# Attention, convolution and product-key expert block, followed by two looped layers

A Trainium2 kernel in raw Bass, and a series of changes to it. Each change is traced through the code, then its result is given.

Each engine runs its own instruction stream in one block, and explicit semaphores order the streams. SP streams weight units through the four-slot ring `wring` and adaptive-norm tiles through a five-slot ring, while ACT, DVE and Pool split operands into high and low parts for three-product matmuls on the PE. Projections land in the two PSUM banks of `pj`; attention, norm sums, expert queries and scores use the six banks of `aux`, and ACT or DVE copies them out. For the experts, DVE picks the best keys, Pool gathers the chosen rows into 14 pair slots, and the PE sums them through diagonal weights. A `Fori` loop then runs two further layers on the same buffers, with counts scaled by the loop index.

## The inputs

The reference program's inputs, by name, type and shape:

~~~text
x: float32 [1, 256, 1024]
c: float32 [1, 1024]
norm1_w: float32 [1024]
norm2_w: float32 [1024]
w_ada: float32 [1024, 6144]
b_ada: float32 [6144]
w_in: float32 [1024, 3656]
q_norm_w: float32 [64]
k_norm_w: float32 [64]
conv_w: float32 [3, 512]
conv_b: float32 [512]
attn_out_norm_w: float32 [512]
conv_out_norm_w: float32 [512]
w_out: float32 [1024, 1024]
peer_wq: float32 [1024, 2048]
peer_subkeys: float32 [8, 2, 128, 128]
peer_u: float32 [16384, 1024]
peer_v: float32 [16384, 1024]
w_in_2: float32 [2, 1024, 4864]
b_in_2: float32 [2, 4864]
attn_sinks_2: float32 [2, 8]
gmlp_ln_g_2: float32 [2, 512]
gmlp_ln_b_2: float32 [2, 512]
w_spatial_2: float32 [2, 4, 128, 128]
b_spatial_2: float32 [2, 4, 128]
w_branch_attn_2: float32 [2, 512, 1024]
w_branch_gmlp_2: float32 [2, 512, 1024]
w_out_2: float32 [2, 1024, 1024]
b_out_2: float32 [2, 1024]
ln_g_2: float32 [2, 1024]
ln_b_2: float32 [2, 1024]
~~~

## The kernel

This version passes the check below. Parts that the changes do not touch are left out, as marked.

~~~python
from collections import namedtuple
from contextlib import ExitStack
import concourse.bass as bass
from concourse import mybir
ALU = mybir.AluOpType
ACT = mybir.ActivationFunctionType
AX = mybir.AxisListType.X
F32 = mybir.dt.float32
F32R = mybir.dt.float32r
I32 = mybir.dt.int32
U32 = mybir.dt.uint32
P = 128
T = 256
NT = T // P
D = 1024
KC = D // P
HEADS, DH = 8, 64
HC = HEADS * DH // P
TOPK = 64
IDX_SCALE = (64 ** -0.5) * (8 ** -0.5)
ATT_SCALE = DH ** -0.5
EXPERT_HEADS, KEYS, PICKS = 8, 128, 16
LAYERS = 2
ALPHA = (2 * LAYERS) ** 0.25
RMS_EPS, LN_EPS = 1e-6, 1e-5
LOW = -3.0e38
MASKED = -1.0e30
RING = 4
PRING = 4
WUNIT = KC * 256
WPIECE = KC * P
ADA_RING = 5
UNIT_0_AFTER = 12
ADA_TILES = 6 * D // P
SLOTS, LOW_SLOTS = 14, 6
PAIRS = SLOTS - LOW_SLOTS
AHEAD = 2
EXPERTS = 4
N1W, N2W, B_ADA, CONV_W, CONV_B, ATT_W, CNV_W, Q_W, K_W, COLS = 0, 8, 16, 64, 76, 80, 84, 88, 89, 90
BQ, BK, BUG, BZG, BZA, BGA, BGG, BOUT, LNG, LNB, LCOLS = 0, 4, 5, 9, 13, 17, 25, 33, 41, 49, 57
RV, RVG, RSP, LROWS = 0, 128, 640, 1152
def halves(name, n=512, chunks=KC, width=256):
    return [(name, at, min(width, n - at), chunks) for at in range(0, n, width)]
# ... lines 44 to 47 left out
MIX_UNITS = len(UNITS_1)
def queries_of(h):
    return ("wq", h * 2 * KEYS, 2 * KEYS, KC)
def keys_of(h):
    return ("sub", h * 2 * KEYS, 4 * KEYS, 1)
# ... lines 53 to 57 left out
Piece = namedtuple("Piece", "unit column chunks place")
def pieces(units):
    out, place = [], 0
    for n, (name, at, width, chunks) in enumerate(units):
        for j in range(width // P):
            out.append(Piece(n, j * P, chunks, place))
            place += 1
        place += name == "idx"
    return out, -(-place // PRING) * PRING
ADA_AFTER = {3: range(16, 21), 6: (21, 22), 7: (23, 24), 8: (25, 26), 9: (27, 28), 18: range(29, 40), 22: range(40, 48)}
PIECES_1, SPAN_1 = pieces(UNITS_1[:MIX_UNITS])
PIECES_2, SPAN_2 = pieces(UNITS_2)
LO_1 = "d" * 4 + "p" * 17 + "d" * 16
HI_2 = "paap" + "a" * 10 + "pa" * 4 + "a" * 40
LO_2 = "p" + "d" * 37 + "p" * 20 + "d" * 4
assert len(LO_1) == len(PIECES_1) and len(LO_2) == len(PIECES_2)
def ada_column(n):
    return n if n >= 2 * KC else n // 2 + (KC if n % 2 == 0 else 0)
def starts(units):
    at = [0]
    for _, _, width, chunks in units:
        at.append(at[-1] + width * chunks)
    return at
AT_1, AT_2 = starts(UNITS_1), starts(UNITS_2)
GROUP = 4
LAYER_STEPS = 32
# ... lines 84 to 93 left out
LAST_PICK = NT * EXPERT_HEADS * PICKS - 1
LOW_PICKS = LAST_PICK // SLOTS * SLOTS
assert LAST_PICK % SLOTS < PAIRS
GROUPS_BEFORE = [0]
for g in range(NT * EXPERT_HEADS):
    GROUPS_BEFORE.append(GROUPS_BEFORE[-1] + len(groups_of(g)))
def head1(h):
    return 2 * (h % 4) + h // 4
class Chain:
    def __init__(self, eng, sem, spare=None):
        self.eng, self.sem, self.base, self.n, self.spare = eng, sem, 0, 0, spare
    def mark(self, ins):
        self.n += 1
        ins.then_inc(self.sem, 1)
    def wait(self, back=0):
        self.eng.wait_ge(self.sem, self.base + self.n - back)
        if self.spare is not None:
            self.eng.sem_inc(self.spare)
    def link(self, ins):
        self.mark(ins)
        self.wait()
    def enter(self, i, per):
        self.start = self.base + self.n
        self.base, self.n, self.per = i * per + self.start, 0, per
    def leave(self, trips):
        assert self.n == self.per, (self.n, self.per)
        self.base, self.n, self.spare = self.start + trips * self.per, 0, None
def build(nc, a, out):
    ctx = ExitStack()
    with ctx:
        def sb(name, shape, dt=F32):
            return ctx.enter_context(nc.sbuf_tensor(name, shape, dt))
        def sem(name):
            return ctx.enter_context(nc.semaphore(name))
        wring = sb("wring", [P, RING, WUNIT])
        with ExitStack() as rounded_parts:
            whi, wlo = [rounded_parts.enter_context(nc.sbuf_tensor(n, [P, PRING, WPIECE], F32R)) for n in ("whi", "wlo")]
            xh, xl = [rounded_parts.enter_context(nc.sbuf_tensor(n, [P, KC, T], F32R)) for n in ("xh", "xl")]
# ... lines 132 to 158 left out
        class Area:
            def __init__(self, ap, at=0):
                self.ap, self.at = ap, at
            def take(self, n):
                self.at += n
                assert self.at <= self.ap.shape[1]
                return self.ap[:, self.at - n:self.at]
        r1 = Area(flat)
        ada = r1.take(ADA_RING * D).rearrange("p (s d) -> p s d", s=ADA_RING)
        cbc = r1.take(D)
        sq = r1.take(KC * T).rearrange("p (c t) -> p c t", t=T)
        p_buf = [r1.take(HEADS * P), r1.take(HEADS * T)]
        pt_buf = [r1.take(HEADS * P), r1.take(HEADS * T)]
        cc = r1.take(HC * T).rearrange("p (c t) -> p c t", t=T)
        ytok = r1.take(NT * 512).rearrange("p (n f) -> p n f", n=NT)
        w1 = Area(work[:, :])
        iqT = w1.take(HC * T).rearrange("p (c t) -> p c t", t=T)
        ikT = w1.take(T)
        iw = w1.take(NT * HEADS).rearrange("p (n h) -> p n h", n=NT)
        qn = w1.take(HC * T).rearrange("p (c t) -> p c t", t=T)
        kn = w1.take(HC * T).rearrange("p (c t) -> p c t", t=T)
        v1 = w1.take(NT * 512).rearrange("p (n f) -> p n f", n=NT)
        score = [w1.take(P), w1.take(T)]
        left = [w1.take(P), w1.take(T)]
        keep = [w1.take(P), w1.take(T)]
# ... lines 184 to 203 left out
        negtop = w3.take(1)
        gate = [w3.take(PICKS) for _ in range(EXPERTS)]
        gate_sum = [w3.take(1) for _ in range(EXPERTS)]
        gate_inv = [w3.take(1) for _ in range(EXPERTS)]
        dots = [w3.take(PICKS) for _ in range(2)]
        act_dots = [w3.take(PICKS) for _ in range(2)]
        weight = [w3.take(PICKS) for _ in range(2)]
        assert w3.at <= 4096
        count16 = sb("count16", [P, PICKS], I32)
        def pair(n):
            k = n % SLOTS
            return rows[:, k, :] if k < PAIRS else low_pairs[:, k - PAIRS, :]
        r4 = Area(flat)
        qT = r4.take(HC * T).rearrange("p (c t) -> p c t", t=T)
        kT = r4.take(T)
        v2 = r4.take(NT * P).rearrange("p (n f) -> p n f", n=NT)
        vg = r4.take(NT * 512).rearrange("p (n f) -> p n f", n=NT)
        p2 = r4.take(HEADS * (P + T))
        p2_buf = [p2[:, 0:HEADS * P], p2[:, HEADS * P:]]
# ... lines 223 to 239 left out
        def full(ap):
            return ap.bitcast(F32)
        pj = ctx.enter_context(nc.psum_tensor("pj", [P, 2, 512], F32))
        aux = ctx.enter_context(nc.psum_tensor("aux", [P, 6, 512], F32))
        peer_sum = [aux[:, 2 + 2 * t:4 + 2 * t, :].rearrange("p b n -> p (b n)") for t in range(NT)]
        h2_tok = [pj[:, :, :].rearrange("p b n -> p (b n)"), aux[:, 0:2, :].rearrange("p b n -> p (b n)")]
        x_loaded, c_loaded, cols_loaded, par_loaded = sem("x_loaded"), sem("c_loaded"), sem("cols_loaded"), sem("par_loaded")
        w_loaded = [sem(f"w_loaded{s}") for s in range(RING)]
        ada_loaded = [sem(f"ada_loaded{s}") for s in range(ADA_RING)]
        ada_used = sem("ada_used")
        pool_chain, dve_chain, act_chain = sem("pool_chain"), sem("dve_chain"), sem("act_chain")
        pool_spare, dve_spare, sp_spare = sem("pool_spare"), sem("dve_spare"), sem("sp_spare")
        const_ready = sem("const_ready")
        c_silu = sem("c_silu")
        squares = sem("squares")
        sums = sem("sums")
        h_weighted, rstd_ready, mod_ready = sem("h_weighted"), sem("rstd_ready"), sem("mod_ready")
        std_ready = sem("std_ready")
        h_ready = sem("h_ready")
        h_scaled = sem("h_scaled")
# ... lines 260 to 271 left out
        def at(l, per, k):
            return k if l is None else l * per + k
# ... lines 274 to 309 left out
        def chunk_out(m, l=None, width=T):
            b, j, _, _ = (SEATS_1 if l is None else SEATS_2)[m]
            return pj[:, b % 2, j * T:j * T + width]
        def chunk_wait(eng, m, l=None):
            if l is None:
                eng.wait_ge(proj, SEATS_1[m][3])
            else:
                eng.wait_ge(proj, l * M2 + (M1 + SEATS_2[m][3]))
# ... lines 318 to 346 left out
        def w_wait(eng, n, l=None):
            if l is None:
                eng.wait_ge(w_loaded[n % RING], 16 * (n // RING + 1))
            else:
                eng.wait_ge(w_loaded[(N1 + n) % RING], l * (16 * N2 // RING) + 16 * ((N1 + n) // RING + 1))
        def w_slot(n, l=None):
            _, _, width, chunks = (UNITS_1 if l is None else UNITS_2)[n]
            s = n % RING if l is None else (N1 + n) % RING
            return wring[:, s, 0:chunks * width].rearrange("p (k n) -> p k n", n=width)
        def parts(n, l=None):
            piece = (PIECES_1 if l is None else PIECES_2)[n]
            return [z[:, piece.place % PRING, 0:piece.chunks * P].rearrange("p (k n) -> p k n", n=P) for z in (whi, wlo)]
        def part_pairs(n):
            def at_(k, l):
                s = (PIECES_1 if l is None else PIECES_2)[n].place % PRING
                return [z[:, s:s + 2, k * P:(k + 1) * P] for z in (whi, wlo)]
            return at_
        def piece_of_unit(n, l=None):
            piece = (PIECES_1 if l is None else PIECES_2)[n]
            return w_slot(piece.unit, l)[:, :, piece.column:piece.column + P]
# ... lines 367 to 399 left out
        def last_piece(u, plan):
            return max(n for n, z in enumerate(plan) if z.unit == u)
        def q1(h, t):
            return qn[64 * (h // 4):64 * (h // 4) + 64, h % 4, t * P:(t + 1) * P]
        def k1(h, s):
            return kn[64 * (h // 4):64 * (h // 4) + 64, h % 4, 0:s]
        def q2(h, t):
            return qT[64 * (h // 4):64 * (h // 4) + 64, h % 4, t * P:(t + 1) * P]
        def k2(h, s):
            return kT[64 * (h // 4):64 * (h // 4) + 64, 0:s]
        def probs(buf, t, h):
            s = (t + 1) * P
            return buf[t][:, h * s:(h + 1) * s]
        def probs_T(buf, t, s):
            return buf[t][:, s * HEADS * P:(s + 1) * HEADS * P].rearrange("p (h q) -> p h q", q=P)
        def logit_bank(t, h):
            return aux[:, h // 4, (h % 4) * P:(h % 4 + 1) * P] if t == 0 else \
                aux[:, 2 + h // 2, (h % 2) * T:(h % 2 + 1) * T]
        block = ctx.enter_context(nc.Block())
        @block.sync
        def _(sp):
            sp.dma_start(xT[:, :, :], a["xT"].rearrange("c p t -> p c t")).then_inc(x_loaded, 16)
            def load_ada(n):
                if n >= ADA_RING:
                    sp.wait_ge(ada_used, n - ADA_RING + 1)
                sp.dma_start(ada[:, n % ADA_RING, :], a["w_ada"][ada_column(n)]).then_inc(ada_loaded[n % ADA_RING], 16)
            def load_unit(n):
                sp.dma_start(wring[:, n % RING, 0:AT_1[n + 1] - AT_1[n]], a["w1"][:, AT_1[n]:AT_1[n + 1]]).then_inc(w_loaded[n % RING], 16)
            for n in range(2 * KC):
                load_ada(n)
                if n == UNIT_0_AFTER - 1:
                    load_unit(0)
            for n, (name, at, width, chunks) in enumerate(UNITS_1):
                if n >= RING:
                    was = n - RING
                    if was < MIX_UNITS:
                        split_wait(sp, last_piece(was, PIECES_1))
                        if UNITS_1[was][0] == "idx":
                            sp.wait_ge(proj, DONE_1[last_piece(was, PIECES_1)] + 1)
                    elif UNITS_1[was][0] == "wq":
                        sp.wait_ge(queries, UNITS_1[was][1] // P + 2)
                    else:
                        sp.wait_ge(expert_scores, UNITS_1[was][1] // (2 * KEYS) + 2)
                if n:
                    load_unit(n)
                for k in ADA_AFTER.get(n, ()):
                    load_ada(k)
            sp.wait_ge(queries, 2 * EXPERT_HEADS)
            sp.wait_ge(expert_scores, EXPERT_HEADS)
            with sp.Fori(0, LAYERS) as l:
                for n, (name, at, width, chunks) in enumerate(UNITS_2):
                    slot = (N1 + n) % RING
                    if n == 1:
                        sp.wait_ge(pair_loaded[LAST_PICK % SLOTS], 16 * (LAST_PICK // SLOTS + 1))
                        sp.sem_inc(sp_spare)
                    if n >= RING:
                        last = last_piece(n - RING, PIECES_2)
                        if last and PIECES_2[last - 1].unit == n - RING and LO_2[last - 1] != LO_2[last]:
                            split_wait(sp, last - 1, l)
                            sp.sem_inc(sp_spare)
                        split_wait(sp, last, l)
                    else:
                        k = last_piece(n - RING + N2, PIECES_2)
                        who = LO_2[k]
                        sp.wait_ge(w_lo[who], l * LO_2.count(who) + (LO_1.count(who) - LO_2[k + 1:].count(who)))
                    sp.dma_start(wring[:, slot, 0:width * chunks],
                                 a["w2"][bass.ds(l, 1), :, AT_2[n]:AT_2[n + 1]].rearrange("o p n -> (o p) n")).then_inc(w_loaded[slot], 16)
            sp.wait_ge(x_ready, KC * (1 + LAYERS))
            sp.dma_start(out.rearrange("c p t -> p c t"), xT[:, :, :]).then_inc(stored, 16)
            sp.wait_ge(stored, 16)
        @block.gpsimd
        def _(pool):
            chain = Chain(pool, pool_chain)
            spare = pool_spare
            pool.memset(eps[:, 0:1], RMS_EPS).then_inc(const_ready, 1)
            pool.memset(eps[:, 1:2], LN_EPS).then_inc(const_ready, 1)
            pool.memset(ones[:, :], 1.0).then_inc(const_ready, 1)
            pool.memset(mean[:, :], 1.0 / D).then_inc(const_ready, 1)
            chain.link(pool.memset(ident[:, :], 0.0))
# ... lines 479 to 488 left out
            for c in range(KC):
                pool.wait_ge(h_weighted, c + 1)
                pool.tensor_tensor(hT[:, c, :], hT[:, c, :], rstd[:, :], ALU.mult).then_inc(h_scaled, 1)
            for n in range(4, 12):
                split_lo(pool, "p", n)
# ... lines 494 to 502 left out
                               pattern=[[0, LAYERS * 4], [1, P]], channel_multiplier=-1).then_inc(const_ready, 1)
            base = 4 + 2 + 4 + 4 + NT
            for c in range(HC):
                pool.wait_ge(taken_act, base + 4 + c + 1)
                pool.tensor_tensor(u[:, c, 2:], u[:, c, 2:], cc[:, c, :], ALU.mult).then_inc(u_ready, 1)
            for g in range(NT * EXPERT_HEADS):
                pool.wait_ge(routed, g + 1)
                for j in range(PICKS):
                    n = g * PICKS + j
                    if n >= SLOTS:
                        pool.wait_ge(pair_used, n - SLOTS + 1)
                    pool.indirect_dma_start(
                        out=pair(n), out_offset=None, in_=a["peer_uv"],
                        in_offset=bass.IndirectOffsetOnAxis(ap=expert[g % EXPERTS][:, j:j + 1], axis=0)) \
                        .then_inc(pair_loaded[n % SLOTS], 16)
            pool.iota(distance, pattern=[[-1, T]], base=P, channel_multiplier=1).then_inc(bias_iota, 1)
            pool.wait_ge(bias_lin, HEADS)
            chain.link(pool.affine_select(out=bias8[:, :, :], in_=bias8[:, :, :], compare_op=ALU.is_ge, fill=MASKED,
                                          base=P, pattern=[[0, HEADS], [-1, T]], channel_multiplier=1))
# ... lines 522 to 524 left out
            with pool.Fori(0, LAYERS) as l:
# ... lines 526 to 528 left out
                pool.wait_ge(x_ready, l * KC + KC)
                pool.wait_ge(taken_dve, l * D2 + D1)
                pool.sem_inc(spare)
                for c in range(KC):
# ... lines 533 to 539 left out
        def _(act):
            chain = Chain(act, act_chain)
            act.dma_start(cbc, a["c"].partition_broadcast(P).rearrange("p o d -> p (o d)")).then_inc(c_loaded, 16)
            act.dma_start(cols[:, :], a["cols"]).then_inc(cols_loaded, 16)
            act.wait_ge(c_loaded, 16)
            nc.scalar.activation(cbc, cbc, ACT.Silu).then_inc(c_silu, 1)
            act.wait_ge(x_loaded, 16)
            for c in range(KC):
                nc.scalar.activation(sq[:, c, :], xT[:, c, :], ACT.Square).then_inc(squares, 1)
            act.wait_ge(cols_loaded, 16)
            for c in range(KC):
                nc.scalar.activation(hT[:, c, :], xT[:, c, :], ACT.Copy, scale=cols[:, N1W + c:N1W + c + 1]).then_inc(h_weighted, 1)
            act.wait_ge(const_ready, 2)
            act.wait_ge(sums, 1)
            nc.scalar.activation(rstd[:, :], aux[:, 0, 0:T], ACT.Sqrt, bias=eps[:, 0:1], scale=1.0 / D).then_inc(std_ready, 1)
            rounded = [0]
            def round_to(n, l=None):
                for k in range(rounded[0], n):
                    if l is None or HI_2[k] == "a":
                        split_hi(act, k, l)
                rounded[0] = n
# ... lines 561 to 574 left out
            def take(dst, func=ACT.Copy, l=None, width=T, sq_to=None, **kw):
                m = taken[0]
                taken[0] += 1
                chunk_wait(act, m, l)
                if sq_to is not None:
                    nc.scalar.activation(sq_to, chunk_out(m, l, width), ACT.Square).then_inc(qk_sq, 1)
                nc.scalar.activation(dst, chunk_out(m, l, width), func, **kw).then_inc(taken_act, 1)
# ... lines 582 to 600 left out
            def qk_root(n):
                for b in range(2):
                    act.wait_ge(qk_sum, 2 * n + b + 1)
                    nc.scalar.activation(sq[:, 4 * n + 2 * b:4 * n + 2 * b + 2, :].rearrange("p c t -> p (c t)"),
                                         aux[:, 2 * n + b, :], ACT.Sqrt, bias=eps[:, 0:1], scale=1.0 / DH).then_inc(qk_std, 1)
# ... lines 606 to 614 left out
            def exps(s, buf, t, l=None):
                act.wait_ge(s["negmax"], at(l, NT, t + 1))
                for h in range(HEADS):
                    nc.scalar.activation(probs(buf, t, h), probs(buf, t, h), ACT.Exp, bias=smax[:, t, h:h + 1],
                                         accum_out=ssum[:, t, h:h + 1]).then_inc(s["probs"], 1)
# ... lines 620 to 639 left out
            for c in range(HC):
                act.wait_ge(conv_y, c + 1)
                nc.scalar.activation(sq[:, c, :], cc[:, c, :], ACT.Square).then_inc(conv_sq, 1)
            for t in range(NT):
                act.wait_ge(att1["y_sq"], t + 1)
                nc.scalar.activation(ystat[:, t, 1:2], ystat[:, t, 0:1], ACT.Sqrt, bias=eps[:, 0:1], scale=1.0 / 512) \
                    .then_inc(att1["y_std"], 1)
            act.wait_ge(conv_sum, 1)
            nc.scalar.activation(rstd[:, :], aux[:, 4, 0:T], ACT.Sqrt, bias=eps[:, 0:1], scale=1.0 / 512).then_inc(conv_std, 1)
            for t in range(NT):
                ts = slice(t * P, (t + 1) * P)
                act.wait_ge(att1["y_turned"], t + 1)
                for c in range(HC):
                    nc.scalar.activation(yaT[:, c, ts], aux[:, 2 + t, c * P:(c + 1) * P], ACT.Copy,
                                         scale=cols[:, ATT_W + c:ATT_W + c + 1]).then_inc(att1["y_done"], 1)
                act.wait_ge(att1["y_done"], (t + 1) * HC)
                nc.scalar.copy(xh[:, 0:HC, ts], yaT[:, :, ts]).then_inc(mix_hi, 1)
            for c in range(HC):
                act.wait_ge(conv_done, c + 1)
                nc.scalar.copy(xh[:, HC + c, :], cc[:, c, :]).then_inc(mix_hi, 1)
            halves_ = [slice(t * P, (t + 1) * P) for t in range(NT)]
            for c in range(KC - 1):
                act.wait_ge(taken_dve, c + 1)
                nc.scalar.activation(sq[:, c, :], xT[:, c, :], ACT.Square).then_inc(squares, 1)
                if c in (1, 3):
                    round_to(c + 34)
            act.wait_ge(early_added, 1)
            nc.scalar.activation(sq[:, KC - 1, 0:P], xT[:, KC - 1, 0:P], ACT.Square).then_inc(squares, 1)
            act.wait_ge(taken_dve, KC)
            nc.scalar.activation(sq[:, KC - 1, P:T], xT[:, KC - 1, P:T], ACT.Square).then_inc(squares, 1)
            for t, ts in enumerate(halves_):
                act.wait_ge(sums, 2 + t)
                nc.scalar.activation(rstd[:, ts], aux[:, 2 + t, 0:P], ACT.Sqrt, bias=eps[:, 0:1], scale=1.0 / D).then_inc(std_ready, 1)
            def shift(t):
                for c in range(KC):
                    act.wait_ge(h_scaled, (1 + t) * KC + c + 1)
                    h = hT[:, c, halves_[t]]
                    nc.scalar.activation(h, h, ACT.Identity, bias=mod[:, 3 * KC + c:3 * KC + c + 1]).then_inc(h_ready, 1)
            def score_query(h):
                ts = slice(P if h == 0 else 0, T)
                for s in range(2):
                    act.wait_ge(queries, 2 * h + s + 1)
                    if h >= 2:
                        act.wait_ge(expert_scores, h - 1)
                    nc.scalar.copy(pq[:, h % 2, s, ts], aux[:, 4 + s, ts]).then_inc(queries_out, 1)
            def score_out(h):
                act.wait_ge(expert_scores, h + 1)
                first = 1 if h == 0 else 0
                nc.scalar.copy(s_all[:, h + first * EXPERT_HEADS::EXPERT_HEADS, :],
                               aux[:, h % 2, first * 2 * KEYS:].rearrange("p (n k) -> p n k", k=2 * KEYS)).then_inc(scores_out, 1)
# ... lines 690 to 693 left out
            act.wait_ge(early_scores, 1)
            nc.scalar.copy(s_all[:, 0, :], aux[:, 0, 0:2 * KEYS]).then_inc(early_scores_out, 1)
            shift(1)
            def gate_exps(g):
                act.wait_ge(routed, g + 1)
                nc.scalar.activation(gate[g % EXPERTS], top, ACT.Exp, bias=negtop, accum_out=gate_sum[g % EXPERTS]).then_inc(gate_exp, 1)
            for h in range(AHEAD + 1):
                score_query(h)
# ... lines 702 to 704 left out
            for g in range(NT * EXPERT_HEADS):
                for k, (first, size) in enumerate(groups_of(g)):
# ... lines 707 to 710 left out
                    for j in range(first, first + size):
                        if g:
                            act.wait_ge(pair_used, (g - 1) * PICKS + j + 1)
                        nc.scalar.activation(diag[:, j, :], ident[:, :], ACT.Copy, scale=weight[g % 2][:, j:j + 1]).then_inc(diag_ready, 1)
                    h = g + AHEAD + 1
                    if h < EXPERT_HEADS and k == 1:
# ... lines 717 to 726 left out
            def input_hi(l):
                for c in range(KC):
                    act.wait_ge(x_ready, l * KC + (c + 1))
                    nc.scalar.copy(xh[:, c, :], xT[:, c, :]).then_inc(xh_ready, 1)
# ... lines 731 to 733 left out
                def col(n):
                    return lcol[:, bass.ds(l, 1), n:n + 1].rearrange("p o n -> p (o n)")
# ... lines 736 to 812 left out
        def _(pe):
# ... lines 814 to 822 left out
            def by_parts(o, w, x, start=True, stop=True):
                mm(o, w[0], x[0], start=start, stop=False)
                mm(o, w[0], x[1], start=False, stop=False)
                return mm(o, w[1], x[0], start=False, stop=stop)
            def input_parts(ready, count, at=0):
                seen = set()
                def chunk_parts(k):
                    if k not in seen:
                        pe.wait_ge(ready, count(k))
                        seen.add(k)
                    return xh[:, at + k, :], xl[:, at + k, :]
                return chunk_parts
            def whole(x, n, l=None, between=None, done=1):
                for _ in range(n):
                    hi, lo = parts(next_pieces(1, l), l)
                    chunks = hi.shape[1]
                    m = chunk[0]
                    chunk[0] += 1
                    bank_free(pe, m, l)
                    for k in range(chunks):
                        ins = by_parts(chunk_out(m, l), (hi[:, k, :], lo[:, k, :]), x(k), k == 0, k == chunks - 1)
                        if between:
                            between(k)
                    ins.then_inc(proj, done)
# ... lines 847 to 890 left out
            def qk_sums(n):
                pe.wait_ge(qk_sq, 4 * n + 4)
                pe.wait_ge(idx_relu, 2 + 2 * n)
                for b in range(2):
                    mm(aux[:, 2 * n + b, :], blk[:, :], sq[:, 4 * n + 2 * b:4 * n + 2 * b + 2, :].rearrange("p c t -> p (c t)"),
                       start=True, stop=True).then_inc(qk_sum, 1)
            qk_sums(0)
            token_major(h_in)
# ... lines 899 to 922 left out
            def turn_y(s, y, l=None):
                for t in range(NT):
                    pe.wait_ge(s["y_ready"], at(l, NT, t + 1))
                    for c in range(HC):
                        ins = nc.tensor.transpose(aux[:, 2 + t, c * P:(c + 1) * P], y[:, t, c * P:(c + 1) * P], ident[:, :])
                    ins.then_inc(s["y_turned"], 1)
# ... lines 929 to 932 left out
            whole(h_in, 4)
            whole(h_in, 4)
            turn_p(att1, p_buf)
            sum_v(att1, pt_buf, lambda h, k: v1[:, k, head1(h) * DH:(head1(h) + 1) * DH])
            for c in range(HC):
                pe.wait_ge(conv_sq, c + 1)
                ins = mm(aux[:, 4, 0:T], ones[:, :], sq[:, c, :], start=(c == 0), stop=(c == HC - 1))
            ins.then_inc(conv_sum, 1)
            turn_y(att1, ytok)
            mixed_in = input_parts(mix_split, lambda k: max(k + 1 + NT - HC, NT))
            for c in range(0, KC + 2, 2):
                if c < KC:
                    whole(mixed_in, 2)
                for k in range(max(c - 2, 0), c):
                    for t in range(NT):
                        pe.wait_ge(squares, KC + k + 1 if k < KC - 1 else 2 * KC + t)
                        ins = mm(aux[:, 2 + t, 0:P], ones[:, :], sq[:, k, t * P:(t + 1) * P], start=(k == 0), stop=(k == KC - 1))
                        if k == KC - 1:
                            ins.then_inc(sums, 1)
            def turn_h2(t):
                for c in range(KC):
                    ins = nc.tensor.transpose(h2_tok[t][:, c * P:(c + 1) * P], hT[:, c, t * P:(t + 1) * P], ident[:, :])
                ins.then_inc(h2_turned, 1)
            def score_query(h):
                n = UNITS_1.index(queries_of(h))
                w_wait(pe, n)
                w = w_slot(n)
                ts = slice(P if h == 0 else 0, T)
                for s in range(2):
                    if h:
                        pe.wait_ge(queries_out, 2 * h + s - 1)
                    for k in range(KC):
                        ins = mm(aux[:, 4 + s, ts], w[:, k, s * P:(s + 1) * P], hT[:, k, ts], start=(k == 0), stop=(k == KC - 1))
                    ins.then_inc(queries, 1)
            def score_keys(h):
                n = UNITS_1.index(keys_of(h - h % 2))
                w_wait(pe, n)
                w = w_slot(n)
                pe.wait_ge(queries_out, 2 * h + 2)
                if h >= 2:
                    pe.wait_ge(scores_out, h - 1)
                for t in range(1 if h == 0 else 0, NT):
                    for s in range(2):
                        ins = mm(aux[:, h % 2, (2 * t + s) * KEYS:(2 * t + s + 1) * KEYS], pq[:, h % 2, s, t * P:(t + 1) * P],
                                 w[:, 0, (2 * (h % 2) + s) * KEYS:(2 * (h % 2) + s + 1) * KEYS], start=True, stop=True)
                ins.then_inc(expert_scores, 1)
            def sum_pair(t, n):
                pe.wait_ge(diag_ready, n + 1)
                for c in range(KC):
                    ins = mm(peer_sum[t][:, c * P:(c + 1) * P], pair(n)[:, D + c * P:D + (c + 1) * P], diag[:, n % PICKS, :],
                             start=(n % (EXPERT_HEADS * PICKS) == 0 and c % 4 == 0), stop=False, skip_group_check=True)
                ins.then_inc(pair_used, 1)
            def early_scores_of_head_0():
                w_wait(pe, UNITS_1.index(queries_of(0)))
                w = w_slot(UNITS_1.index(queries_of(0)))
                for s in range(2):
                    for k in range(KC):
                        if s == 0:
                            pe.wait_ge(h_ready, KC + k + 1)
                        ins = mm(aux[:, 4 + s, 0:P], w[:, k, s * P:(s + 1) * P], hT[:, k, 0:P], start=(k == 0), stop=(k == KC - 1))
                    ins.then_inc(early_query, 1)
                n = UNITS_1.index(keys_of(0))
                w_wait(pe, n)
                for s in range(2):
                    pe.wait_ge(early_query_out, s + 1)
                    ins = mm(aux[:, 0, s * KEYS:(s + 1) * KEYS], pq[:, 0, s, 0:P], w_slot(n)[:, 0, s * KEYS:(s + 1) * KEYS], start=True, stop=True)
                ins.then_inc(early_scores, 1)
            early_scores_of_head_0()
            pe.wait_ge(taken_dve, KC)
            turn_h2(0)
            pe.wait_ge(h_ready, 3 * KC)
            score_query(0)
            pe.wait_ge(early_scores_out, 1)
            score_keys(0)
            for h in range(1, AHEAD + 1):
                score_query(h)
                score_keys(h)
            for g in range(NT * EXPERT_HEADS):
                if g == EXPERT_HEADS - AHEAD - 1:
                    pe.wait_ge(scores_out, EXPERT_HEADS)
                    turn_h2(1)
                for k, (first, size) in enumerate(groups_of(g)):
# ... lines 1015 to 1021 left out
            with pe.Fori(0, LAYERS) as l:
                chunk[0], piece[0] = 0, 0
                pe.wait_ge(const_ready, 10)
                def bias_row(n, width):
                    return brow[:, bass.ds(l, 1), n:n + width].rearrange("o l n -> o (l n)")
# ... lines 1027 to 1034 left out
                for t in range(NT):
# ... lines 1036 to 1038 left out
                    ins = mm(chunk_out(m, l)[:, ts], ones[0:1, :], bias_row(RV, P), start=False, stop=True)
                ins.then_inc(proj, 1)
                token_major(x, lambda at, n: bias_row(RVG + at, n), l)
                pe.wait_ge(taken_act, l * A2 + (A1 + 6))
# ... lines 1043 to 1061 left out
                for c in range(0, KC + 2, 2):
                    if c < KC:
                        whole(merged, 2, l)
                    for k in range(max(c - 2, 0), c):
                        pe.wait_ge(taken_dve, l * D2 + (D1 + 2 * KC + k + 1))
                        ins = mm(aux[:, 0, 0:T], mean[:, :], res[:, k, :], start=(k == 0), stop=(k == KC - 1))
                ins.then_inc(means, 1)
# ... lines 1069 to 1073 left out
        def _(dve):
            v = nc.vector
            spare = dve_spare
            chain = Chain(dve, dve_chain)
            def ada_dots(lo, hi):
                for n in range(lo, hi):
                    dve.wait_ge(ada_loaded[n % ADA_RING], 16 * (n // ADA_RING + 1))
                    tile = ada[:, n % ADA_RING, :]
                    v.tensor_tensor_reduce(tile, tile, cbc, 1.0, 0.0, ALU.mult, ALU.add,
                                           mod[:, ada_column(n):ada_column(n) + 1]).then_inc(ada_used, 1)
            def ada_bias(lo, hi):
                dve.wait_ge(ada_used, hi)
                chain.link(v.tensor_tensor(mod[:, lo:hi], mod[:, lo:hi], cols[:, B_ADA + lo:B_ADA + hi], ALU.add))
            def ada_tiles(lo, hi):
                ada_dots(lo, hi)
                ada_bias(lo, hi)
            def part(n):
                return mod[:, n * KC:(n + 1) * KC]
            def second_norm():
                chain.link(v.tensor_scalar(gain[:, :], part(4), 1.0, None, ALU.add))
                chain.link(v.tensor_tensor(gain[:, :], gain[:, :], cols[:, N2W:N2W + KC], ALU.mult))
                for t in range(NT):
                    ts = slice(t * P, (t + 1) * P)
                    dve.wait_ge(std_ready, 2 + t)
                    chain.link(v.reciprocal(rstd[:, ts], rstd[:, ts]))
                    for c in range(KC):
                        v.scalar_tensor_tensor(hT[:, c, ts], xT[:, c, ts], gain[:, c:c + 1], rstd[:, ts], ALU.mult, ALU.mult).then_inc(h_scaled, 1)
            dve.wait_ge(c_silu, 1)
            dve.wait_ge(cols_loaded, 16)
            lowered = [0]
            def low_to(n, l=None):
                for k in range(lowered[0], n):
                    split_lo(dve, "d", k, l)
                lowered[0] = n
            def h_low(c):
                dve.wait_ge(h_ready, c + 1)
                v.tensor_tensor(xl[:, c, :], hT[:, c, :], full(xh[:, c, :]), ALU.subtract).then_inc(h_split, 1)
            dve.wait_ge(const_ready, 3)
            for c in range(KC):
                ada_dots(2 * c, 2 * c + 2)
                if c == 2:
                    dve.wait_ge(std_ready, 1)
                    v.reciprocal(rstd[:, :], rstd[:, :]).then_inc(rstd_ready, 1)
                dve.wait_ge(ada_used, 2 * c + 2)
                v.tensor_scalar(gain[:, c:c + 1], mod[:, KC + c:KC + c + 1], cols[:, B_ADA + KC + c:B_ADA + KC + c + 1], ones[:, 0:1],
                                ALU.add, ALU.add).then_inc(mod_ready, 1)
                v.tensor_tensor(mod[:, c:c + 1], mod[:, c:c + 1], cols[:, B_ADA + c:B_ADA + c + 1], ALU.add).then_inc(mod_ready, 1)
                for k in {3: (0, 1), 4: (2, 3), 5: (4,), 6: (5,), 7: (6,)}.get(c, ()):
                    h_low(k)
# ... lines 1123 to 1214 left out
            for t in range(NT):
                ts = slice(t * P, (t + 1) * P)
                dve.wait_ge(mix_hi, t + 1)
                v.tensor_tensor(xl[:, 0:HC, ts], yaT[:, :, ts], full(xh[:, 0:HC, ts]), ALU.subtract).then_inc(mix_split, 1)
            for c in range(HC):
                dve.wait_ge(mix_hi, NT + c + 1)
                v.tensor_tensor(xl[:, HC + c, :], cc[:, c, :], full(xh[:, HC + c, :]), ALU.subtract).then_inc(mix_split, 1)
            late = 4 * KC
            ada_dots(3 * KC + ADA_RING, late)
            for c in range(KC):
                if c in (2, 4):
                    low_to(33 + c)
                m = M1 - KC + c
                chunk_wait(dve, m)
                if c < KC - 1:
                    v.scalar_tensor_tensor(xT[:, c, :], chunk_out(m), mod[:, 2 * KC + c:2 * KC + c + 1], xT[:, c, :], ALU.mult, ALU.add) \
                        .then_inc(taken_dve, 1)
                    ada_dots(late + c, late + c + 1)
                else:
                    for t in range(NT):
                        ts = slice(t * P, (t + 1) * P)
                        v.scalar_tensor_tensor(xT[:, c, ts], chunk_out(m)[:, ts], mod[:, 2 * KC + c:2 * KC + c + 1], xT[:, c, ts], ALU.mult, ALU.add) \
                            .then_inc(taken_dve if t else early_added, 1)
            ada_dots(late + KC - 1, late + KC)
            ada_bias(3 * KC, 5 * KC)
            dve.wait_ge(early_added, 1)
            dve.wait_ge(taken_dve, KC)
            second_norm()
            ada_tiles(5 * KC, 6 * KC)
            def flat2(ap):
                return ap.rearrange("p s k -> p (s k)")
            def top16(*lists):
                n = len(lists)
                for half in range(2):
                    hs = slice(8 * half, 8 * half + 8)
                    for k, (src, rest, values, index) in enumerate(lists):
                        if half:
                            chain.wait(back=2 * (n - 1) - k)
                        chain.mark(v.max(values[:, hs], rest if half else src))
                    for k, (src, rest, values, index) in enumerate(lists):
                        chain.wait(back=n - 1 + (k if half == 0 else 0))
                        chain.mark(v.max_index(index[:, hs], values[:, hs], rest if half else src))
                        if half == 0:
                            chain.mark(v.match_replace(rest, values[:, hs], src, LOW))
                chain.wait()
            def route_halves(g):
                if g == 0:
                    dve.wait_ge(early_scores_out, 1)
                else:
                    dve.wait_ge(scores_out, min(g, EXPERT_HEADS - 1) + 1)
# ... lines 1265 to 1273 left out
            def route_experts(g):
# ... lines 1275 to 1281 left out
                if g >= EXPERTS:
                    dve.wait_ge(pair_used, (g - EXPERTS + 1) * PICKS)
                v.scalar_tensor_tensor(expert[g % EXPERTS], picked[:, 0, :], float(KEYS), picked[:, 1, :], ALU.mult, ALU.add).then_inc(routed, 1)
            def route(g):
                route_halves(g)
                route_pairs(g)
                route_experts(g)
# ... lines 1289 to 1294 left out
            def weigh(g, k, first, size):
                some = slice(first, first + size)
                dve.wait_ge(dots_act, GROUPS_BEFORE[g] + k + 1)
                v.scalar_tensor_tensor(weight[g % 2][:, some], act_dots[g % 2][:, some], gate_inv[g % EXPERTS], gate[g % EXPERTS][:, some],
                                       ALU.mult, ALU.mult).then_inc(weighted, 1)
            def join(t):
                for c in range(KC):
                    x = xT[:, c, t * P:(t + 1) * P]
                    ins = v.scalar_tensor_tensor(x, peer_sum[t][:, c * P:(c + 1) * P], mod[:, 5 * KC + c:5 * KC + c + 1], x, ALU.mult, ALU.add)
                    if t:
                        ins.then_inc(x_ready, 1)
            for g in range(AHEAD):
                route(g)
            for g in range(NT * EXPERT_HEADS):
                t, nxt = g // EXPERT_HEADS, g + AHEAD
                if g % EXPERT_HEADS == 0:
                    dve.wait_ge(h2_turned, t + 1)
                dve.wait_ge(gate_exp, g + 1)
                chain.link(v.reciprocal(gate_inv[g % EXPERTS], gate_sum[g % EXPERTS]))
                for k, (first, size) in enumerate(groups_of(g)):
                    for j in range(first, first + size):
# ... lines 1316 to 1333 left out
            with dve.Fori(0, LAYERS) as l:
                chain.enter(l, LAYER_STEPS)
                chain.spare = spare
                def taken(n):
                    dve.wait_ge(taken_act, l * A2 + (A1 + n))
                def col(n):
                    return lcol[:, bass.ds(l, 1), n:n + 1].rearrange("p o n -> p (o n)")
                lowered[0] = 1
                def merged_low(c):
                    dve.wait_ge(merged_hi, l * KC + (c + 1))
                    v.tensor_tensor(xl[:, c, :], sga[:, c, :], full(xh[:, c, :]), ALU.subtract).then_inc(merged_split, 1)
# ... lines 1345 to 1355 left out
                for t in range(NT):
# ... lines 1357 to 1360 left out
                    dve.wait_ge(att2["negmax"], l * NT + (t + 1))
                    v.tensor_tensor(ssink[:, t, :], smax[:, t, :], sk, ALU.add).then_inc(att2["sink_in"], 1)
                    low_to(16 + 2 * t, l)
                low_to(26, l)
# ... lines 1365 to 1423 left out
def kernel(**inputs):
# ... lines 1425 to 1434 left out
    def col(z):
        return z.reshape(-1, P).T
# ... lines 1437 to 1443 left out
    def cut(z, n, width):
        return z[..., at2[n]:at2[n] + width]
# ... lines 1446 to 1470 left out
    for name, z in arrays.items():
        arrays[name] = z = np.ascontiguousarray(z)
        aps[name] = nc.dram_tensor("in_" + name, z.shape, mybir.dt.from_np(z.dtype), kind="ExternalInput").ap()
    out = nc.dram_tensor("out_T", (KC, P, T), F32, kind="ExternalOutput").ap()
# ... lines 1475 to 1478 left out
~~~

## The check

Each version is built for the chip and then run in the instruction-level simulator with its race detector on. The run must end, and the outputs must be finite and agree with the reference within bounds. A version can fail by a data race (a PSUM bank conflict among them), a semaphore race, a deadlock, NaN or inf, wrong values, a read of memory that it has not written, or a refusal by the build. The simulator fills memory that was never written with NaN and refuses most reads of bytes that still belong to an earlier tile.

## Change 1, to the kernel above

~~~diff
--- before.py
+++ after.py
@@ -669,7 +669,7 @@
             nc.scalar.activation(sq[:, KC - 1, P:T], xT[:, KC - 1, P:T], ACT.Square).then_inc(squares, 1)
             for t, ts in enumerate(halves_):
                 act.wait_ge(sums, 2 + t)
-                nc.scalar.activation(rstd[:, ts], aux[:, 2 + t, 0:P], ACT.Sqrt, bias=eps[:, 0:1], scale=1.0 / D).then_inc(std_ready, 1)
+                nc.scalar.activation(rstd[:, ts], aux[:, 5, ts], ACT.Sqrt, bias=eps[:, 0:1], scale=1.0 / D).then_inc(std_ready, 1)
             def shift(t):
                 for c in range(KC):
                     act.wait_ge(h_scaled, (1 + t) * KC + c + 1)
@@ -939,16 +939,14 @@
                 ins = mm(aux[:, 4, 0:T], ones[:, :], sq[:, c, :], start=(c == 0), stop=(c == HC - 1))
             ins.then_inc(conv_sum, 1)
             turn_y(att1, ytok)
-            mixed_in = input_parts(mix_split, lambda k: max(k + 1 + NT - HC, NT))
-            for c in range(0, KC + 2, 2):
-                if c < KC:
-                    whole(mixed_in, 2)
-                for k in range(max(c - 2, 0), c):
-                    for t in range(NT):
-                        pe.wait_ge(squares, KC + k + 1 if k < KC - 1 else 2 * KC + t)
-                        ins = mm(aux[:, 2 + t, 0:P], ones[:, :], sq[:, k, t * P:(t + 1) * P], start=(k == 0), stop=(k == KC - 1))
-                        if k == KC - 1:
-                            ins.then_inc(sums, 1)
+            whole(input_parts(mix_split, lambda k: max(k + 1 + NT - HC, NT)), KC)
+            for c in range(KC - 1):
+                pe.wait_ge(squares, KC + c + 1)
+                mm(aux[:, 5, 0:T], ones[:, :], sq[:, c, :], start=(c == 0), stop=False, skip_group_check=True)
+            for t in range(NT):
+                pe.wait_ge(squares, 2 * KC + t)
+                mm(aux[:, 5, t * P:(t + 1) * P], ones[:, :], sq[:, KC - 1, t * P:(t + 1) * P], start=False, stop=True,
+                   skip_group_check=True).then_inc(sums, 1)
             def turn_h2(t):
                 for c in range(KC):
                     ins = nc.tensor.transpose(h2_tok[t][:, c * P:(c + 1) * P], hT[:, c, t * P:(t + 1) * P], ident[:, :])
@@ -998,11 +996,9 @@
                     ins = mm(aux[:, 0, s * KEYS:(s + 1) * KEYS], pq[:, 0, s, 0:P], w_slot(n)[:, 0, s * KEYS:(s + 1) * KEYS], start=True, stop=True)
                 ins.then_inc(early_scores, 1)
             early_scores_of_head_0()
-            pe.wait_ge(taken_dve, KC)
             turn_h2(0)
             pe.wait_ge(h_ready, 3 * KC)
             score_query(0)
-            pe.wait_ge(early_scores_out, 1)
             score_keys(0)
             for h in range(1, AHEAD + 1):
                 score_query(h)
~~~

The change gathers the second norm's sums in `aux[:, 5]` after all of `whole`, instead of in banks 2 and 3 between chunks, and drops two PE waits. Two things are to be checked: whether ACT's `Sqrt` read of one half of `aux[:, 5]` is kept apart from the PE's writes to that bank, and whether other waits order `turn_h2(0)` and `score_keys(0)` after the reads that `taken_dve` and `early_scores_out` covered.

`aux[:, 5, ts]` puts both token halves of the sum in one PSUM bank of 512 words. On the PE, the matmul for `t` = 0 waits for `squares` at 16 and raises `sums` from 1 to 2. The matmul for `t` = 1 waits for `squares` at 17 and writes columns 128 to 255. ACT issues the `Square` that makes 17, then waits for `sums` at 2 and reads columns 0 to 127 with `Sqrt`. That read is ordered after the first matmul only; the second waits for nothing that follows the read. The Trainium skill, "PSUM — Partial Sum Buffer", says two engines may not use one bank and quadrant at once, even at disjoint columns.

`turn_h2(0)` follows PE waits for `h_ready` up to 16, which rest on `second_norm()`, and DVE enters that after `dve.wait_ge(taken_dve, KC)`. `score_keys(0)` follows `h_ready` at 24; ACT queues `shift(1)` behind its copy of the early scores, and its queue is strict FIFO. Both removals hold, but the PE's second matmul races ACT's first `Sqrt` on `aux[:, 5]`.

Verdict: it fails with a data race.

Result: the version failed with a data race.

~~~text
PsumBankConflict: PSUM bank conflict (core 0): Activation READ(aux) and the earlier PE WRITE(aux) both use PSUM bank 7, partitions 0-31, and nothing orders them: the earlier instruction is PE instruction #1017 and engine Activation is only synchronized with PE instructions through #1016. Two engines may not access one 2048-byte PSUM bank within the same 32-partition quadrant at the same time, reads included and whether or not their bytes overlap (here partitions 0-127 on PE and 0-127 on Activation): the bank is one single-ported RAM per partition and the hardware does not arbitrate. On trn2 the NEFF runs to completion and NRT reports TRAINIUM_NC_ERROR_TYPE_PSUM_COLLISION (NRT_EXEC_COMPLETED_WITH_ERR, code 1004), a colliding read can return corrupted data and a colliding Activation or DVE write is mostly dropped; measured for every pairing of a PE write, an Activation read or write and a DVE read or write in one block, clean across quadrants and across banks. Order the two with a semaphore wait, or put them on different banks. (neuron-cc's scheduler fences such pairs, in a pass concourse does not run; Tile serializes the accesses to each PSUM bank.)
[cut]
~~~

## Change 2, to the kernel above

~~~diff
--- before.py
+++ after.py
@@ -962,7 +962,7 @@
                     if h:
                         pe.wait_ge(queries_out, 2 * h + s - 1)
                     for k in range(KC):
-                        ins = mm(aux[:, 4 + s, ts], w[:, k, s * P:(s + 1) * P], hT[:, k, ts], start=(k == 0), stop=(k == KC - 1))
+                        ins = mm(aux[:, 4 + s, 0:T], w[:, k, s * P:(s + 1) * P], hT[:, k, :], start=(k == 0), stop=(k == KC - 1))
                     ins.then_inc(queries, 1)
             def score_keys(h):
                 n = UNITS_1.index(keys_of(h - h % 2))
@@ -971,7 +971,7 @@
                 pe.wait_ge(queries_out, 2 * h + 2)
                 if h >= 2:
                     pe.wait_ge(scores_out, h - 1)
-                for t in range(1 if h == 0 else 0, NT):
+                for t in range(NT):
                     for s in range(2):
                         ins = mm(aux[:, h % 2, (2 * t + s) * KEYS:(2 * t + s + 1) * KEYS], pq[:, h % 2, s, t * P:(t + 1) * P],
                                  w[:, 0, (2 * (h % 2) + s) * KEYS:(2 * (h % 2) + s + 1) * KEYS], start=True, stop=True)
~~~

The change makes `score_query(0)` and `score_keys(0)` on the PE compute both token halves, so the first half's queries and scores for head 0 are computed again. Two things are to be checked: whether ACT has copied `aux[:, 4 + s, 0:P]` before `score_query(0)` rewrites it, and whether ACT has copied `aux[:, 0, 0:2 * KEYS]` into `s_all` before `score_keys(0)` rewrites it.

The early query for head 0 lies in `aux[:, 4 + s, 0:P]`. Inside `early_scores_of_head_0()` the PE executes `pe.wait_ge(early_query_out, s + 1)` for `s` = 0 and 1 before it reads `pq[:, 0, s, 0:P]`, so both copies are complete before any later PE instruction. `score_query(0)` comes later still, behind `pe.wait_ge(h_ready, 3 * KC)`, so both halves of `hT` are final at 24. ACT's own `score_query(0)` copies columns 128 to 255 only, after `queries` rises, so the rewritten first half is read by nobody.

ACT copies `aux[:, 0, 0:2 * KEYS]` into `s_all[:, 0, :]` and raises `early_scores_out`. The PE still executes `pe.wait_ge(early_scores_out, 1)` directly before `score_keys(0)`. Its two added matmuls read `pq[:, 0, s, 0:P]`, filled by the early copies, and write columns 0 to 255. `score_out(0)` has `first` = 1 and reads from column 256, into `s_all` index 8. `queries` still rises twice and `expert_scores` once, so every later count stands.

Verdict: it passes the check.

Result: the version passed the check.

## Change 3, to the kernel above

~~~diff
--- before.py
+++ after.py
@@ -1002,7 +1002,6 @@
             turn_h2(0)
             pe.wait_ge(h_ready, 3 * KC)
             score_query(0)
-            pe.wait_ge(early_scores_out, 1)
             score_keys(0)
             for h in range(1, AHEAD + 1):
                 score_query(h)
~~~

The change removes the PE's wait on `early_scores_out` before `score_keys(0)`. Two things are to be checked: whether the waits on `h_ready` and `queries_out` imply that ACT's copy out of `aux[:, 0, 0:2 * KEYS]` has finished before the PE writes that bank again, and whether the `start=True` matmuls of `score_keys(0)` leave the first half's early scores intact for `s_all`.

ACT's program has `act.wait_ge(early_scores, 1)`, then the copy of `aux[:, 0, 0:2 * KEYS]` into `s_all[:, 0, :]`, then `shift(1)`. The eight activations of `shift(1)` raise `h_ready` from 16 to 24. The PE still executes `pe.wait_ge(h_ready, 3 * KC)`, which is 24, before `score_query(0)`. ScalarE's queue is strict FIFO, as the Trainium skill states in "PSUM — Partial Sum Buffer", so the copy is over once the last activation of `shift(1)` has signalled. `score_keys(0)` adds `pe.wait_ge(queries_out, 2 * h + 2)`, a count of 2 from copies that ACT issues later still. The PE's next write to the bank therefore cannot meet that read.

For head 0 `score_keys` runs `t` = 1 alone and writes columns 256 to 511. Its `start=True` matmuls clear written-bits across the bank and leave the data of columns 0 to 255 alone. Those scores already sit in `s_all` index 0, and `score_out(0)`, with `first` = 1, writes index 8. The first half's scores stay intact.

Verdict: it passes the check.

Result: the version passed the check.

## Change 4, to the kernel above

~~~diff
--- before.py
+++ after.py
@@ -64,7 +64,7 @@
             place += 1
         place += name == "idx"
     return out, -(-place // PRING) * PRING
-ADA_AFTER = {3: range(16, 21), 6: (21, 22), 7: (23, 24), 8: (25, 26), 9: (27, 28), 18: range(29, 40), 22: range(40, 48)}
+ADA_AFTER = {3: range(16, 21), 6: (21, 22), 7: (23, 24), 8: (25, 26), 9: (27, 28), 18: range(29, 40), }
 PIECES_1, SPAN_1 = pieces(UNITS_1[:MIX_UNITS])
 PIECES_2, SPAN_2 = pieces(UNITS_2)
 LO_1 = "d" * 4 + "p" * 17 + "d" * 16
@@ -165,12 +165,12 @@
                 return self.ap[:, self.at - n:self.at]
         r1 = Area(flat)
         ada = r1.take(ADA_RING * D).rearrange("p (s d) -> p s d", s=ADA_RING)
-        cbc = r1.take(D)
         sq = r1.take(KC * T).rearrange("p (c t) -> p c t", t=T)
         p_buf = [r1.take(HEADS * P), r1.take(HEADS * T)]
         pt_buf = [r1.take(HEADS * P), r1.take(HEADS * T)]
         cc = r1.take(HC * T).rearrange("p (c t) -> p c t", t=T)
         ytok = r1.take(NT * 512).rearrange("p (n f) -> p n f", n=NT)
+        cbc = r1.take(D)
         w1 = Area(work[:, :])
         iqT = w1.take(HC * T).rearrange("p (c t) -> p c t", t=T)
         ikT = w1.take(T)
@@ -210,6 +210,9 @@
         weight = [w3.take(PICKS) for _ in range(2)]
         assert w3.at <= 4096
         count16 = sb("count16", [P, PICKS], I32)
+        last_ada = low_pairs[:, 2:, :].rearrange("p s d -> p (s d)").rearrange("p (s d) -> p s d", d=D)
+        LAST_ADA = 5 * KC
+        LAST_ADA_SLOT = PAIRS - 1
         def pair(n):
             k = n % SLOTS
             return rows[:, k, :] if k < PAIRS else low_pairs[:, k - PAIRS, :]
@@ -247,6 +250,7 @@
         w_loaded = [sem(f"w_loaded{s}") for s in range(RING)]
         ada_loaded = [sem(f"ada_loaded{s}") for s in range(ADA_RING)]
         ada_used = sem("ada_used")
+        last_ada_loaded, last_ada_used = sem("last_ada_loaded"), sem("last_ada_used")
         pool_chain, dve_chain, act_chain = sem("pool_chain"), sem("dve_chain"), sem("act_chain")
         pool_spare, dve_spare, sp_spare = sem("pool_spare"), sem("dve_spare"), sem("sp_spare")
         const_ready = sem("const_ready")
@@ -444,6 +448,9 @@
                     load_unit(n)
                 for k in ADA_AFTER.get(n, ()):
                     load_ada(k)
+                if n == MIX_UNITS + 2:
+                    sp.wait_ge(proj, M1)
+                    sp.dma_start(last_ada, a["w_ada"][LAST_ADA:].rearrange("n p d -> p n d")).then_inc(last_ada_loaded, 16)
             sp.wait_ge(queries, 2 * EXPERT_HEADS)
             sp.wait_ge(expert_scores, EXPERT_HEADS)
             with sp.Fori(0, LAYERS) as l:
@@ -509,6 +516,8 @@
                 pool.wait_ge(routed, g + 1)
                 for j in range(PICKS):
                     n = g * PICKS + j
+                    if n == LAST_ADA_SLOT:
+                        pool.wait_ge(last_ada_used, KC)
                     if n >= SLOTS:
                         pool.wait_ge(pair_used, n - SLOTS + 1)
                     pool.indirect_dma_start(
@@ -1087,6 +1096,14 @@
             def ada_tiles(lo, hi):
                 ada_dots(lo, hi)
                 ada_bias(lo, hi)
+            def last_ada_tiles():
+                dve.wait_ge(last_ada_loaded, 16)
+                for c in range(KC):
+                    tile = last_ada[:, c, :]
+                    v.tensor_tensor_reduce(tile, tile, cbc, 1.0, 0.0, ALU.mult, ALU.add,
+                                           mod[:, LAST_ADA + c:LAST_ADA + c + 1]).then_inc(last_ada_used, 1)
+                dve.wait_ge(last_ada_used, KC)
+                chain.link(v.tensor_tensor(mod[:, LAST_ADA:], mod[:, LAST_ADA:], cols[:, B_ADA + LAST_ADA:B_ADA + 6 * KC], ALU.add))
             def part(n):
                 return mod[:, n * KC:(n + 1) * KC]
             def second_norm():
@@ -1229,18 +1246,18 @@
                 if c < KC - 1:
                     v.scalar_tensor_tensor(xT[:, c, :], chunk_out(m), mod[:, 2 * KC + c:2 * KC + c + 1], xT[:, c, :], ALU.mult, ALU.add) \
                         .then_inc(taken_dve, 1)
-                    ada_dots(late + c, late + c + 1)
+                    if c < KC - 2:
+                        ada_dots(late + c, late + c + 1)
                 else:
                     for t in range(NT):
                         ts = slice(t * P, (t + 1) * P)
                         v.scalar_tensor_tensor(xT[:, c, ts], chunk_out(m)[:, ts], mod[:, 2 * KC + c:2 * KC + c + 1], xT[:, c, ts], ALU.mult, ALU.add) \
                             .then_inc(taken_dve if t else early_added, 1)
-            ada_dots(late + KC - 1, late + KC)
+            ada_dots(late + KC - 2, late + KC)
             ada_bias(3 * KC, 5 * KC)
             dve.wait_ge(early_added, 1)
             dve.wait_ge(taken_dve, KC)
             second_norm()
-            ada_tiles(5 * KC, 6 * KC)
             def flat2(ap):
                 return ap.rearrange("p s k -> p (s k)")
             def top16(*lists):
@@ -1303,7 +1320,9 @@
                     ins = v.scalar_tensor_tensor(x, peer_sum[t][:, c * P:(c + 1) * P], mod[:, 5 * KC + c:5 * KC + c + 1], x, ALU.mult, ALU.add)
                     if t:
                         ins.then_inc(x_ready, 1)
-            for g in range(AHEAD):
+            route(0)
+            last_ada_tiles()
+            for g in range(1, AHEAD):
                 route(g)
             for g in range(NT * EXPERT_HEADS):
                 t, nxt = g // EXPERT_HEADS, g + AHEAD
~~~

The change loads the last eight `w_ada` tiles in one DMA into `last_ada`, a part of `low_pairs`, reduces them after `route(0)`, and moves `cbc` to the end of `r1`. Two things are to be checked: whether `proj` at `M1` means that every earlier use of the bytes under `last_ada` is over, and whether the wait at `LAST_ADA_SLOT` keeps gathers off `cbc` and `last_ada` until their last read.

`last_ada` is slots 2 to 5 of `low_pairs`: 4 * 2048 words, eight tiles of 1024. The buffers under `rounded_parts` hold 4096 + 4096 + 2048 + 2048 words, exactly the six slots of `low_pairs`. Their last readers before the layers are the PE's matmuls of `whole(mixed_in, 2)`, which wait for all six `mix_split` counts and so follow DVE's reads of `xh`. The PE's matmuls complete in program order (the Trainium skill, "TensorE: Matmul & The Clock Gate"), and phase two counts `proj` from `M1`. At `M1` those reads are over.

`cbc` now ends `r1`, at words 15360 to 16383, inside row slot 7, which is 14336 to 16383. Gathers 0 to 6 stop at word 14335. Before gather 7 Pool executes `pool.wait_ge(last_ada_used, KC)`, and gathers 10 to 13, the ones into `last_ada`, are issued after it. DVE raises that count eight times in `last_ada_tiles()`, each behind its read of `cbc` and a tile. It needs only `route(0)` and SP's load, and neither waits for a gather.

Verdict: it passes the check.

Result: the version passed the check.

## Change 5, on top of change 4

~~~diff
--- before.py
+++ after.py
@@ -971,7 +971,7 @@
                     if h:
                         pe.wait_ge(queries_out, 2 * h + s - 1)
                     for k in range(KC):
-                        ins = mm(aux[:, 4 + s, ts], w[:, k, s * P:(s + 1) * P], hT[:, k, ts], start=(k == 0), stop=(k == KC - 1))
+                        ins = mm(aux[:, 4 + s, 0:T], w[:, k, s * P:(s + 1) * P], hT[:, k, :], start=(k == 0), stop=(k == KC - 1))
                     ins.then_inc(queries, 1)
             def score_keys(h):
                 n = UNITS_1.index(keys_of(h - h % 2))
@@ -980,7 +980,7 @@
                 pe.wait_ge(queries_out, 2 * h + 2)
                 if h >= 2:
                     pe.wait_ge(scores_out, h - 1)
-                for t in range(1 if h == 0 else 0, NT):
+                for t in range(NT):
                     for s in range(2):
                         ins = mm(aux[:, h % 2, (2 * t + s) * KEYS:(2 * t + s + 1) * KEYS], pq[:, h % 2, s, t * P:(t + 1) * P],
                                  w[:, 0, (2 * (h % 2) + s) * KEYS:(2 * (h % 2) + s + 1) * KEYS], start=True, stop=True)
~~~

The change drops the special case for head 0 from the PE's matmuls in `score_query` and `score_keys`, so that both token halves are computed for every head. Two things are to be checked: whether `aux[:, 0, 0:2 * KEYS]` is rewritten only after the copy that raises `early_scores_out`, and whether `aux[:, 4 + s, 0:P]` is rewritten only after the copies that raise `early_query_out`.

`aux[:, 0, 0:2 * KEYS]` is written by the early matmuls, which raise `early_scores`. ACT waits for that, copies the 256 columns into `s_all[:, 0, :]` and raises `early_scores_out`. The PE executes `pe.wait_ge(early_scores_out, 1)` immediately before `score_keys(0)`, whose four matmuls now cover columns 0 to 511. The rewrite follows the copy. ACT's `score_out(0)` still starts at column 256 because `first` is 1, so the second set of first-half scores is never read.

`aux[:, 4 + s, 0:P]` holds the early query. The PE waits for `early_query_out` at 1 and then 2 before its early score matmuls, and `score_query(0)` stands after them and after `pe.wait_ge(h_ready, 3 * KC)`. Both copies are over, and all 24 counts of `h_ready` are in. ACT's `score_query(0)` writes `pq[:, 0, s, P:T]` only, so the added key matmuls read the `pq` half that the early copies filled. `queries` gains two and `expert_scores` one, as in the version it starts from; the Pool wait on `last_ada_used` is untouched.

Verdict: it passes the check.

Result: the version passed the check.
